# A change to a kernel

A Trainium2 kernel in raw Bass. Each change is traced through the code before it is run; then its result is given, and at the end why.

## The inputs

From the reference program:

~~~python
D_MODEL = 1024
BATCH = 1
SEQ = 1024
DEPTH = 1
DEC_BATCH = 1
DEC_SEQ = 512
PAST_LEN = 128
GRID_W = 64
N_Q_HEADS = 8
N_KV_HEADS = 2
HEAD_DIM = 64
GQA_GROUP = N_Q_HEADS // N_KV_HEADS
ROPE_HALF = HEAD_DIM // 2
ROPE_THETA = 10000.0
Q_BLOCK = 128
N_DN_HEADS = 4
DN_HEAD_DIM = 128
DN_CONV_K = 3
DN_CHUNK = 64
D_FF = 4 * D_MODEL
EPS = 1e-6
ATT_Q = N_Q_HEADS * HEAD_DIM
ATT_KV = N_KV_HEADS * HEAD_DIM
DN_W = N_DN_HEADS * DN_HEAD_DIM
PART_SIZES = [ATT_Q, ATT_KV, ATT_KV, 3 * DN_W, DN_W, 2 * N_DN_HEADS, 2 * N_DN_HEADS, 2 * D_MODEL]
PROJ_WIDTH = sum(PART_SIZES)
SPLIT_IDX = [int(v) for v in np.cumsum(PART_SIZES[:-1])]
kernel_name = "hybrid_gqa_gdn_bidir_encoder"
_drawn_inputs = setup_inputs
def setup_inputs(seed: int = 0) -> dict:
    key = jax.random.key(seed)
    ks = jax.random.split(key, 20)
    f32 = jnp.float32
    def nrm(k, shape, fan_in):
        return jax.random.normal(k, shape, f32) * fan_in ** -0.5
    def gain(k, shape):
        return 1.0 + 0.05 * jax.random.normal(k, shape, f32)
    dt = jnp.exp(jax.random.uniform(ks[8], (DEPTH, 2, N_DN_HEADS), f32,
                                    minval=math.log(1e-3), maxval=math.log(1e-1)))
    return {
        "x_prompt": jax.random.normal(ks[0], (BATCH, SEQ, D_MODEL), f32),
        "x_sample": jax.random.normal(ks[1], (DEC_BATCH, DEC_SEQ, D_MODEL), f32),
        "ln1_pre_g": gain(ks[2], (DEPTH, D_MODEL)),
        "w_in": nrm(ks[3], (DEPTH, D_MODEL, PROJ_WIDTH), D_MODEL),
        "attn_q_norm_g": gain(ks[4], (DEPTH, HEAD_DIM)),
        "attn_k_norm_g": gain(ks[5], (DEPTH, HEAD_DIM)),
        "dn_conv_w": nrm(ks[6], (DEPTH, DN_CONV_K, 3 * DN_W), DN_CONV_K),
        "dn_A_log": jnp.log(jax.random.uniform(ks[7], (DEPTH, 2, N_DN_HEADS), f32, minval=1.0, maxval=16.0)),
        "dn_dt_bias": dt + jnp.log(-jnp.expm1(-dt)),
        "dn_out_norm_g": gain(ks[9], (DEPTH, DN_HEAD_DIM)),
        "w_attn_branch": nrm(ks[10], (DEPTH, ATT_Q, D_MODEL), ATT_Q),
        "w_dn_branch": nrm(ks[11], (DEPTH, DN_W, D_MODEL), DN_W),
        "w_out": nrm(ks[12], (DEPTH, D_MODEL, D_MODEL), D_MODEL),
        "ln1_post_g": gain(ks[13], (DEPTH, D_MODEL)),
        "ln2_pre_g": gain(ks[14], (DEPTH, D_MODEL)),
        "w_ff_in": nrm(ks[15], (DEPTH, D_MODEL, D_FF), D_MODEL),
        "w_ff_out": nrm(ks[16], (DEPTH, D_FF, D_MODEL), D_FF),
        "ln2_post_g": gain(ks[17], (DEPTH, D_MODEL)),
    }
def setup_inputs(seed=0):
    import zlib
    import numpy as np
    out = dict(_drawn_inputs(seed))
    spreads = {}
    factors = {'attn_q_norm_g': 8.0, 'attn_k_norm_g': 8.0}
    for name, (base, spread) in spreads.items():
        noise = np.random.default_rng([zlib.crc32(name.encode()), seed]).standard_normal(out[name].shape)
        drawn = base * np.exp(spread * noise) if base else spread * noise
        out[name] = __import__('jax').numpy.asarray(drawn.astype(out[name].dtype))
    for name, factor in factors.items():
        out[name] = (out[name] * factor).astype(out[name].dtype)
    return out
~~~

## The kernel

This version passes the check below. Parts that the changes do not touch are left out, as marked.

~~~python
from contextlib import ExitStack
import concourse.bass as bass
from concourse import mybir
import numpy as np
F32 = mybir.dt.float32
F32R = mybir.dt.float32r
ACT = mybir.ActivationFunctionType
ALU = mybir.AluOpType
AX = mybir.AxisListType
P = 128
D = 1024
KD = D // P
T0, T1 = 1024, 512
TOK = T0 + T1
NT = TOK // P
# ... lines 16 to 18 left out
NQH, NKVH, HD = 8, 2, 64
NH, DH = 4, 128
# ... lines 21 to 29 left out
def f32(ap):
    return ap.bitcast(F32)
def along(ap, axis, n):
    a = ap.unsqueeze(axis)
    shape = list(a.shape)
    shape[axis] = n
    return a.to_broadcast(shape)
# ... lines 37 to 43 left out
    def sb(self, name, shape, dt=F32):
        return self.ctx.enter_context(self.nc.sbuf_tensor(name, shape, dt))
# ... lines 46 to 56 left out
def split_matmuls(pe, out, pairs, n_k, ahead_of_k=None):
    for k in range(n_k):
        if ahead_of_k:
            ahead_of_k(k)
        for first, (wi, xi) in enumerate(((0, 2), (0, 3), (1, 2))):
            for g, bank in enumerate(out):
                ops = pairs(k, g)
                mm = pe.matmul(bank, ops[wi], ops[xi], start=(k == 0 and first == 0),
# ... lines 65 to 68 left out
def ahead(eng, n, stage1, stage2, early=None):
    def first(u, t):
# ... lines 71 to 85 left out
def project(nc, io):
    with ExitStack() as ctx:
# ... lines 88 to 92 left out
        ident = c.sb("ident_a", [P, P])
# ... lines 94 to 106 left out
        xn_done, xt_done, hi_done, lo_done = (c.sem(n) for n in ("xn_done", "xt_done", "hi_done", "lo_done"))
# ... lines 108 to 117 left out
        def tiles(eng, body, kinds=("plain", "conv", "silu", "ba", "gate"), start=0):
# ... lines 119 to 134 left out
        def _(sp):
            sp.dma_start(gain[:], io["ln1_pre_g"][0].partition_broadcast(P)).then_inc(const_in, 16)
            sp.dma_start(ident[:], io["ident"]).then_inc(const_in, 16)
# ... lines 138 to 151 left out
        def _(pool):
# ... lines 153 to 163 left out
            def split(u, n, kind, col, dst, row):
# ... lines 165 to 168 left out
                pool.tensor_tensor(wlo[:, u], raw[:, u], f32(whi[:, u]), ALU.subtract).then_inc(w_ready[u], 1)
            tiles(pool, split)
        @block.tensor
        def _(pe):
# ... lines 173 to 175 left out
            with pe.Fori(0, NT // 2) as i:
                for u in range(2):
                    t = i * 2 + u
                    pe.wait_ge(xn_done, t + 3)
                    for half in range(2):
                        pe.wait_ge(lo_done, t * 2 + (half + 1))
                        for k in range(4):
                            tr = pe.transpose(xps[:, half, k * P:(k + 1) * P], xn[u][:, (4 * half + k) * P:(4 * half + k + 1) * P], ident[:])
                        tr.then_inc(xt_done, 1)
            pe.wait_ge(lo_done, 2 * NT + 2)
# ... lines 186 to 193 left out
        def _(act):
# ... lines 195 to 197 left out
            def square(u, t):
                act.wait_ge(x_in[u], uses(u, t, 16))
                act.activation(acc[:, u, 0:2].rearrange("p g t -> p (g t)"), xt[:, u, :], ACT.Square, accum_out=stat[:, u, 0:1]).then_inc(ss_done, 1)
            def copy_hi(u, t):
                for half in range(2):
                    act.wait_ge(xt_done, t * 2 + (half + 1))
                    act.activation(ht_hi[:, 4 * half:4 * half + 4, bass.ds(t * P, P)],
                                   xps[:, half].rearrange("p (k t) -> p k t", k=4), ACT.Copy).then_inc(hi_done, 1)
            ahead(act, NT, square, copy_hi)
            def evacuate(u, n, kind, col, dst, row):
# ... lines 208 to 210 left out
                if kind in ("plain", "ba", "conv", "silu"):
                    act.activation(stage[:, u], banks, ACT.Copy).then_inc(acc_used[u], 1)
# ... lines 213 to 232 left out
        def _(dve):
            for u in range(2):
                dve.sem_inc(silu_done[u], 1)
            dve.sem_inc(lo_done, 2)
# ... lines 237 to 241 left out
            def subtract_hi(u, t):
                for half in range(2):
                    dve.wait_ge(hi_done, t * 2 + (half + 1))
                    out = ht_lo[:, 4 * half:4 * half + 4, bass.ds(t * P, P)]
                    hi = f32(ht_hi[:, 4 * half:4 * half + 4, bass.ds(t * P, P)])
                    dve.tensor_tensor(out, xps[:, half].rearrange("p (k t) -> p k t", k=4), hi, ALU.subtract).then_inc(lo_done, 1)
# ... lines 248 to 270 left out
def prepare(nc, io):
    B = 3
    NQK = NQH + NKVH
    QK = NQK * HD
    with ExitStack() as ctx:
# ... lines 276 to 285 left out
        q_split = c.sb("q_split", [P, B, NQH, 2, HD], F32R)
# ... lines 287 to 292 left out
        qt = c.sb("q_t", [P, B, NQH, P])
        kt = c.sb("k_t", [P, B, 2 * NKVH, P])
        ba = c.sb("ba_tok", [P, NT, 4 * NH])
        gain = c.sb("qk_gain", [P, NQK, HD])
        ident = c.sb("ident_b", [P, P])
# ... lines 298 to 309 left out
        def pipeline(eng, turn, scale, finish):
            turn(0, 0, 0)
            with eng.Fori(0, NT // B - 1) as i:
                for u in range(B):
                    scale(u, i * B + u, i)
                    turn((u + 1) % B, i * B + u + 1, i + (u + 1) // B)
                    finish(u, i * B + u, i)
            for t in range(NT - B, NT):
                scale(t % B, t, t // B)
                if t + 1 < NT:
                    turn((t + 1) % B, t + 1, (t + 1) // B)
# ... lines 321 to 323 left out
        with nc.Block("prepare") as block:
            @block.sync
            def _(sp):
                for dst, src in ((gain[:, 0], "attn_q_norm_g"), (gain[:, NQH], "attn_k_norm_g")):
                    sp.dma_start(dst, io[src][0].partition_broadcast(P)).then_inc(s["const_in"], 16)
                sp.dma_start(ident[:], io["ident"]).then_inc(s["const_in"], 16)
# ... lines 330 to 332 left out
                def load(u, t, turned=None):
                    tok = bass.ds(t * P, P)
                    if turned is not None:
                        sp.wait_ge(s["dn_turned"], turned)
# ... lines 337 to 339 left out
                def store(u, t):
# ... lines 341 to 343 left out
                    sp.dma_start(io["k_s"][:, :, tok].rearrange("h p t -> p h t"), kt[:, u]).then_inc(stored[u], 16)
# ... lines 345 to 351 left out
                with sp.Fori(0, NT // B - 1) as i:
# ... lines 353 to 360 left out
            def _(pe):
                pe.sem_inc(s["dn_turned"], B)
                pe.wait_ge(s["const_in"], 80)
                def turn(u, t, n):
                    pe.wait_ge(tile_in[u], n * 64 + 64)
                    pe.wait_ge(s["qkv_copied"], t + 1)
                    pe.wait_ge(s["v_lo_done"], t + 1)
                    for k in range(6):
                        pe.transpose(ps[:, k // 4, (k % 4) * P:(k % 4 + 1) * P], feat[:, u, k], ident[:])
                    pe.transpose(ps[:, 1, 256:256 + 4 * NH], feat_ba[:, u], ident[0:4 * NH, 0:4 * NH]).then_inc(s["qkv_turned"], 1)
                    pe.wait_ge(s["dn_copied"], t + 1)
                    pe.wait_ge(s["dn_scaled"], t + 1)
                    for k in range(16):
                        tr = pe.transpose(ps[:, 2 + k // 4, (k % 4) * P:(k % 4 + 1) * P], feat[:, u, 6 + k], ident[:])
                    tr.then_inc(s["dn_turned"], 1)
                def finish(u, t, n):
# ... lines 377 to 382 left out
                    for g, src in enumerate(sources):
# ... lines 384 to 386 left out
                        for k in range(4):
                            tr = pe.transpose(ps[:, 6 + g % 2, k * P:(k + 1) * P], src[:, k], ident[:])
                        tr.then_inc(s["back_turned"], 1)
                pipeline(pe, turn, none, finish)
            @block.scalar
            def _(act):
# ... lines 393 to 397 left out
                def turn(u, t, n):
                    act.wait_ge(s["qkv_turned"], t + 1)
                    act.wait_ge(stored[u], n * 64 + 64)
                    act.activation(qk[:, u, 0:NQH], ps[:, 0].rearrange("p (n d) -> p n d", d=HD), ACT.Copy)
                    act.activation(qk[:, u, NQH:NQK], ps[:, 1, 0:P].rearrange("p (n d) -> p n d", d=HD), ACT.Copy)
                    act.activation(v_split[:, u, :, 0], ps[:, 1, P:2 * P].rearrange("p (n d) -> p n d", d=HD), ACT.Copy)
                    act.activation(ba[:, bass.ds(t, 1), :].rearrange("p a n -> p (a n)"), ps[:, 1, 256:256 + 4 * NH], ACT.Copy).then_inc(s["qkv_copied"], 1)
                    act.wait_ge(s["qkv_copied"], t + 2)
                    act.activation(qk_sq[:, u], qk[:, u], ACT.Square).then_inc(s["qk_squared"], 1)
                    act.wait_ge(s["dn_turned"], t + (B + 1))
                    act.activation(dn_sq[:, u], ps[:, 2:4].rearrange("p b (n d) -> p (b n) d", d=DH), ACT.Square).then_inc(s["dn_squared"], 1)
                    act.activation(pack[:, u, V_TOK], ps[:, 4], ACT.Copy)
                    act.activation(pack[:, u, Z_TOK], ps[:, 5], ACT.Copy).then_inc(s["dn_copied"], 1)
                def finish(u, t, n):
                    targets = [pack[:, u, Q_T].rearrange("p (h d) -> p h d", h=NH),
                               pack[:, u, K_T].rearrange("p (h d) -> p h d", h=NH), qt[:, u, 0:4], qt[:, u, 4:8], kt[:, u]]
                    for g, dst in enumerate(targets):
                        act.wait_ge(s["back_turned"], t * 5 + (g + 1))
                        act.activation(dst, ps[:, 6 + g % 2].rearrange("p (n d) -> p n d", n=4), ACT.Copy).then_inc(s["back_copied"], 1)
                pipeline(act, turn, none, finish)
                BETA, G, X, E, L, R = range(6)
                act.activation(gates[:, BETA], ba[:, :, 0:2 * NH], ACT.Sigmoid).then_inc(s["gate_step"], 1)
                act.activation(alog[:, 1], alog[:, 0], ACT.Exp).then_inc(s["gate_step"], 1)
                act.wait_ge(s["x_done"], 1)
                act.activation(gates[:, E], gates[:, X], ACT.Abs).then_inc(s["gate_step"], 1)
                act.wait_ge(s["gate_step"], 3)
                act.activation(gates[:, L], gates[:, E], ACT.Exp, scale=-1.0).then_inc(s["gate_step"], 1)
                act.wait_ge(s["gate_step"], 4)
                act.activation(gates[:, E], gates[:, L], ACT.Ln, bias=one[:]).then_inc(s["gate_step"], 1)
# ... lines 427 to 430 left out
            def _(dve):
# ... lines 432 to 434 left out
                def turn(u, t, n):
                    dve.wait_ge(s["qkv_copied"], t + 2)
                    dve.tensor_tensor(v_split[:, u, :, 1], ps[:, 1, P:2 * P].rearrange("p (n d) -> p n d", d=HD),
                                      f32(v_split[:, u, :, 0]), ALU.subtract).then_inc(s["v_lo_done"], 1)
                    dve.wait_ge(s["qk_squared"], t + 1)
                    dve.tensor_reduce(rstd[:, u, 0], qk_sq[:, u], AX.X, ALU.add).then_inc(s["qk_summed"], 1)
                    dve.wait_ge(s["qk_summed"], t + 1)
                    dve.tensor_scalar(rstd[:, u, 0], rstd[:, u, 0], 1.0 / HD, EPS, ALU.mult, ALU.add).then_inc(s["qk_mean"], 1)
                    dve.wait_ge(s["dn_squared"], t + 1)
                    dve.tensor_reduce(dn_rs[:, u, 0], dn_sq[:, u], AX.X, ALU.add).then_inc(s["dn_summed"], 1)
                    dve.wait_ge(s["dn_summed"], t + 1)
                    dve.tensor_scalar(dn_rs[:, u, 0, 0:NH], dn_rs[:, u, 0, 0:NH], DH, DH * EPS, ALU.mult, ALU.add)
                    dve.tensor_scalar(dn_rs[:, u, 0, NH:2 * NH], dn_rs[:, u, 0, NH:2 * NH], EPS, None, ALU.add).then_inc(s["dn_mean"], 1)
                def scale(u, t, n):
                    dve.wait_ge(s["qk_rms"], t + 1)
                    dve.tensor_tensor(qk[:, u], qk[:, u], along(rstd[:, u, 1], 2, HD), ALU.mult).then_inc(s["qk_scaled"], 1)
                    dve.wait_ge(s["dn_rs_done"], t + 1)
                    dve.tensor_tensor(dn_q[:, u].rearrange("p (h d) -> p h d", h=NH), ps[:, 2].rearrange("p (h d) -> p h d", h=NH),
                                      along(dn_rs[:, u, 1, 0:NH], 2, DH), ALU.mult)
                    dve.tensor_tensor(pack[:, u, K_TOK].rearrange("p (h d) -> p h d", h=NH), ps[:, 3].rearrange("p (h d) -> p h d", h=NH),
                                      along(dn_rs[:, u, 1, NH:2 * NH], 2, DH), ALU.mult).then_inc(s["dn_scaled"], 1)
                def finish(u, t, n):
                    dve.wait_ge(s["qk_gained"], t + 1)
                    dve.tensor_tensor(rot_a[:, u], qk_g[:, u], along(rope[:, bass.ds(t, 1), 0].rearrange("p a d -> p (a d)"), 1, NQK),
# ... lines 459 to 463 left out
                    k_rot = along(rot_a[:, u, NQH:NQK], 2, 2)
                    dve.tensor_copy(q_split[:, u, :, 0], rot_a[:, u, 0:NQH])
                    dve.tensor_copy(k_split[:, u, :, 0], k_rot).then_inc(s["rot_step"], 1)
                    dve.wait_ge(s["rot_step"], t * 3 + 3)
                    dve.tensor_tensor(q_split[:, u, :, 1], rot_a[:, u, 0:NQH], f32(q_split[:, u, :, 0]), ALU.subtract)
                    dve.tensor_tensor(k_split[:, u, :, 1], k_rot, f32(k_split[:, u, :, 0]), ALU.subtract).then_inc(s["split_done"], 1)
                pipeline(dve, turn, scale, finish)
            @block.gpsimd
            def _(pool):
# ... lines 473 to 476 left out
                for h in range(1, NQH):
                    pool.tensor_copy(gain[:, h], gain[:, 0])
                pool.tensor_copy(gain[:, NQH + 1], gain[:, NQH]).then_inc(s["const_done"], 1)
                pool.wait_ge(s["const_done"], 1)
                pool.tensor_scalar(gain[:, 0:NQH], gain[:, 0:NQH], HD ** -0.5, None, ALU.mult).then_inc(s["const_done"], 1)
                pool.wait_ge(s["const_done"], 2)
                def turn(u, t, n):
                    pool.wait_ge(s["qk_mean"], t + 1)
                    pool.tensor_tensor(rstd[:, u, 1], rstd[:, u, 0], mhalf[:], ALU.pow).then_inc(s["qk_rms"], 1)
                    pool.wait_ge(s["dn_mean"], t + 1)
                    pool.tensor_tensor(dn_rs[:, u, 1], dn_rs[:, u, 0], mhalf[:, 0:2 * NH], ALU.pow).then_inc(s["dn_rs_done"], 1)
                def scale(u, t, n):
                    pool.wait_ge(s["qk_scaled"], t + 1)
                    pool.tensor_tensor(qk_g[:, u], qk[:, u], gain[:], ALU.mult).then_inc(s["qk_gained"], 1)
                    pool.wait_ge(s["qk_gained"], t + 1)
                    x = qk_g[:, u].rearrange("p n (h r j) -> p n h r j", h=2, r=2)
                    y = rot_b[:, u].rearrange("p n (h r j) -> p n h r j", h=2, r=2)
                    sin = rope[:, bass.ds(t, 1), 1].rearrange("p a (h r j) -> p (a h) r j", h=2, r=2)
                    for r in range(2):
                        op = pool.tensor_tensor(y[:, :, :, r], x[:, :, :, 1 - r], along(sin[:, :, r], 1, NQK), ALU.mult)
                    op.then_inc(s["rot_b_done"], 1)
                pipeline(pool, turn, scale, none)
                BETA, G, X, E, L, R = range(6)
                pool.wait_ge(s["qkv_copied"], NT + 1)
                pool.tensor_tensor(gates[:, X], ba[:, :, 2 * NH:4 * NH], along(dtb[:], 1, NT), ALU.add).then_inc(s["x_done"], 1)
                pool.wait_ge(s["x_done"], 1)
                pool.tensor_scalar(gates[:, R], gates[:, X], 0.0, None, ALU.max).then_inc(s["x_done"], 1)
                pool.wait_ge(s["gate_step"], 5)
                pool.wait_ge(s["x_done"], 2)
                pool.tensor_tensor(gates[:, R], gates[:, R], gates[:, E], ALU.add).then_inc(s["x_done"], 1)
                pool.tensor_scalar(alog[:, 1], alog[:, 1], -1.0, None, ALU.mult).then_inc(s["x_done"], 1)
                pool.wait_ge(s["x_done"], 4)
                pool.tensor_tensor(gates[:, G], gates[:, R], along(alog[:, 1], 1, NT), ALU.mult).then_inc(s["x_done"], 1)
    end_phase(nc, c)
def attend(nc, io):
    GROUPS = [(0, 0, T0 // P), (4, 0, T0 // P), (T0 // P, T0 // P, T1 // P)]
    NGR = 2 * len(GROUPS)
    group = [(u, *g) for u in range(2) for g in GROUPS]
# ... lines 515 to 528 stand in the diff
        o_feat = c.sb("o_feat", [P, 2, 512])
        o_tok = c.sb("o_tok", [P, 2, 4, P])
        attn = c.sb("attn_tok", [P, NT, NQH, HD])
        ident = c.sb("ident_c", [P, P])
        score_ps = c.ps("score_ps", [P, 2, 2, 512])
        turn_ps = c.ps("turn_ps", [P, 2, 512])
        out_ps = c.ps("out_ps", [P, 2, 512])
        head_in, head_used = c.sems2("head_in"), c.sems2("head_used")
# ... lines 537 to 563 stand in the diff
                sp.dma_start(ident[:], io["ident"]).then_inc(s["ident_in"], 16)
                with sp.Fori(0, NKVH) as kv:
                    with sp.Fori(0, 2) as pair:
                        for u in range(2):
                            sp.wait_ge(head_used[u], kv * 2 + pair + 1)
                            sp.dma_start(f32(q[:, u]), io["q_s"][bass.ds(kv * 4 + pair * 2 + u, 1)].rearrange("a p t -> p (a t)")).then_inc(head_in[u], 16)
                            sp.dma_start(f32(k[:, u]), io["k_s"][bass.ds(kv * 2, 2)].rearrange("a p t -> p a t")).then_inc(head_in[u], 16)
                            sp.dma_start(f32(v[:, u]), io["v_s"][bass.ds(kv, 1)].rearrange("a p t d -> p (a t) d")).then_inc(head_in[u], 16)
                sp.wait_ge(s["o_added"], 4 * NGR + 2)
                sp.dma_start(io["at_s"], attn[:].rearrange("p t h d -> p (t h d)")).then_inc(s["stored"], 16)
                sp.wait_ge(s["stored"], 16)
            @block.tensor
# ... lines 576 to 667 stand in the diff
                with pool.Fori(0, NQH // 2) as it:
                    for n in range(NGR):
                        u, q0, k0, nk = group[n]
                        pool.wait_ge(s["o_scaled"], it * NGR + (n + 3))
                        pool.tensor_tensor(attn[:, q0:q0 + 4, bass.ds(it * 2 + u, 1), :].rearrange("p t a d -> p t (a d)"),
                                           o_tok[:, n % 2, :, 0:HD], o_tok[:, n % 2, :, HD:P], ALU.add).then_inc(s["o_added"], 1)
    end_phase(nc, c)
LEVELS = [2 ** n for n in range(1, 7)]
FWD, BWD = range(2)
def deltanet(nc, io):
    NM = 3 + len(LEVELS)
    INCL, STRICT, NEG_M1 = range(3)
    EGC, TAIL, TOTAL = range(3)
    K_TOK, V_TOK, K_T, Q_T = range(4)
    NL = len(LEVELS)
    with ExitStack() as ctx:
        c = Core(nc, ctx, "deltanet")
        masks = c.sb("masks", [P, 2, NM, P])
        ident = c.sb("ident_d", [P, P])
        ones = c.sb("ones_d", [P, P])
        bg = c.sb("bg", [P, 2, NT, 2 * NH])
        pack = c.sb("pack_in", [P, 2, 2, 4, DNW])
        out = c.sb("dn_out", [P, 2, 2, DNW])
        def work(name):
            return c.sb(name, [P, 2, NH, P])
        def work2(name):
            return c.sb(name, [P, 2, 2, NH, P])
        g_cut, decay, decay_m, decay_b = (work(n) for n in ("g_cut", "decay", "decay_m", "decay_b"))
        low_t, qk_d, r = (work2(n) for n in ("low_t", "qk_d", "r_inv"))
        t_inv, x_m, k_dec, z, v_new, state, q_state = (work(n) for n in ("t_inv", "x_m", "k_dec", "z_in", "v_new", "state", "q_state"))
        small = c.sb("beta_g", [P, 2, 2, 2, NH])
        exps = c.sb("g_exps", [P, 2, 2, 3, NH])
        neg_egc = c.sb("neg_egc", [P, 2, 2, NH])
        ps = c.ps("dn_ps", [P, 2, 4, 512])
        BA, BB, BC, BD = range(4)
        names = ("small_done", "cut_done", "sums_mm", "sums_exp", "gates_mm", "exp_done", "decay_m_done", "decay_b_done", "neg_done", "kk_mm", "qk_mm",
                 "low_done", "qk_done", "r_masked", "r_init", "r_turned", "turned", "t_init", "t_upd", "r_upd", "r_final", "x_mm", "x_done", "tx_mm",
# ... lines 705 to 709 left out
        def steps(eng, stages, before=None):
# ... lines 711 to 721 left out
            for q, (base, n) in enumerate(SEQS):
                if before and q:
                    before(q, base)
                with eng.Fori(0, n // 2 - 1) as i:
# ... lines 726 to 729 left out
        with nc.Block("deltanet") as block:
            @block.sync
            def _(sp):
                sp.dma_start(masks[:].rearrange("p a m j -> p (a m j)"), io["masks"]).then_inc(const_in, 16)
                sp.dma_start(ident[:], io["ident"]).then_inc(const_in, 16)
# ... lines 735 to 747 left out
            def _(pe):
# ... lines 749 to 752 left out
                def heads(dst, lhs, rhs):
                    for h in range(NH):
                        mm = pe.matmul(dst[:, h * P:(h + 1) * P], lhs(h), rhs(h), start=True, stop=True)
                    return mm
                def block_of(a, d, p, which):
                    return lambda h: a[:, d, p, which, h * P:(h + 1) * P]
                def gate_sums(d, p, g, tile, q):
                    pe.wait_ge(s["small_done"][d], g + 1)
                    if not isinstance(g, int) or g:
                        pe.wait_ge(s["q_state_done"][d], g)
                    for n, lhs in enumerate((masks[:, d, INCL], masks[:, d, STRICT], ones[:])):
                        mm = pe.matmul(ps[:, d, BD, n * NH:(n + 1) * NH], lhs, small[:, d, p, 1], start=True, stop=True)
                    mm.then_inc(s["sums_mm"][d], 1)
# ... lines 766 to 776 left out
                def turn(d, src):
                    for h in range(NH):
                        tr = pe.transpose(ps[:, d, BA, h * P:(h + 1) * P], src[:, h], ident[:])
                    return tr
                def turn_r(d, p, g, tile, q):
                    pe.wait_ge(s["r_init"][d], g + 1)
                    turn(d, r[:, d, p]).then_inc(s["r_turned"][d], 1)
                def grow_x(n):
                    def stage(d, p, g, tile, q):
# ... lines 786 to 788 left out
                        else:
                            pe.wait_ge(s["t_upd"][d], g * (NL - 1) + n)
                            turn(d, t_inv[:, d]).then_inc(s["turned"][d], 1)
# ... lines 792 to 803 left out
                def state_products(d, p, g, tile, q):
                    pe.wait_ge(s["qk_done"][d], NT if isinstance(g, int) and g == NT - 1 else g + 2)
# ... lines 806 to 813 left out
                def new_products(d, p, g, tile, q):
# ... lines 815 to 817 left out
                    pe.wait_ge(s["t_init"][d], NT if isinstance(g, int) and g == NT - 1 else g + 2)
# ... lines 819 to 831 left out
            def _(act):
                for d in range(2):
                    act.sem_inc(s["q_state_done"][d], 1)
                def exp_sums(d, p, g, tile, q):
                    act.wait_ge(s["sums_mm"][d], g + 1)
                    act.activation(exps[:, d, p].rearrange("p a h -> p (a h)"), ps[:, d, BD, 0:3 * NH], ACT.Exp).then_inc(s["sums_exp"][d], 1)
                def exp_decay(d, p, g, tile, q):
                    act.wait_ge(s["gates_mm"][d], g + 1)
                    act.activation(decay[:, d].rearrange("p h t -> p (h t)"), ps[:, d, BD], ACT.Exp).then_inc(s["exp_done"][d], 1)
                def first_t(d, p, g, tile, q):
                    act.wait_ge(s["r_turned"][d], g + 1)
                    act.activation(t_inv[:, d].rearrange("p h t -> p (h t)"), ps[:, d, BA], ACT.Copy).then_inc(s["t_init"][d], 1)
                def copy_turned(n):
                    def stage(d, p, g, tile, q):
                        act.wait_ge(s["turned"][d], g * (NL - 1) + n)
                        act.activation(r[:, d, p].rearrange("p h t -> p (h t)"), ps[:, d, BA], ACT.Copy).then_inc(s["r_upd"][d], 1)
                    return stage
                def scale_q_state(d, p, g, tile, q):
                    act.wait_ge(s["qs_mm"][d], g + 1)
                    for h in range(NH):
                        op = act.activation(q_state[:, d, h], ps[:, d, BD, h * P:(h + 1) * P], ACT.Copy, scale=exps[:, d, p, EGC, h:h + 1])
# ... lines 853 to 856 left out
            def _(dve):
# ... lines 858 to 867 left out
                def mask_x(n):
                    def stage(d, p, g, tile, q):
                        dve.wait_ge(s["x_mm"][d], g * NL + (n + 1))
                        dve.tensor_tensor(x_m[:, d], ps[:, d, BB].rearrange("p (h t) -> p h t", h=NH), along(masks[:, d, 3 + n], 1, NH),
                                          ALU.mult).then_inc(s["x_done"][d], 1)
                    return stage
                def subtract(n):
                    def stage(d, p, g, tile, q):
                        dve.wait_ge(s["tx_mm"][d], g * NL + (n + 1))
                        dst, done = (t_inv[:, d], "t_upd") if n < NL - 1 else (r[:, d, p], "r_final")
                        dve.tensor_tensor(dst, dst, ps[:, d, BC].rearrange("p (h t) -> p h t", h=NH), ALU.subtract).then_inc(s[done][d], 1)
# ... lines 879 to 886 left out
                def make_v_new(d, p, g, tile, q):
                    dve.wait_ge(s["y_mm"][d], g + 1)
                    dve.tensor_tensor(v_new[:, d], ps[:, d, BC].rearrange("p (h t) -> p h t", h=NH), along(small[:, d, p, 0], 2, P),
# ... lines 890 to 901 left out
                for n in range(NL):
# ... lines 903 to 905 left out
                    stages.append((subtract(n), False))
                steps(dve, stages + [(f, False) for f in (make_z, make_v_new, update_state, outputs)])
            @block.gpsimd
            def _(pool):
# ... lines 910 to 919 left out
                def cut_gates(d, p, g, tile, q):
                    pool.wait_ge(s["small_done"][d], g + 1)
                    pool.tensor_tensor(g_cut[:, d], along(masks[:, d, STRICT], 1, NH), along(small[:, d, p, 1], 2, P), ALU.mult).then_inc(s["cut_done"][d], 1)
                def mask_decay(d, p, g, tile, q):
                    pool.wait_ge(s["exp_done"][d], g + 1)
                    pool.tensor_tensor(decay_m[:, d], decay[:, d], along(masks[:, d, INCL], 1, NH), ALU.mult).then_inc(s["decay_m_done"][d], 1)
                    pool.wait_ge(s["decay_m_done"][d], g + 1)
                    pool.tensor_tensor(decay_b[:, d], decay_m[:, d], along(small[:, d, p, 0], 2, P), ALU.mult).then_inc(s["decay_b_done"][d], 1)
                def first_r(d, p, g, tile, q):
                    pool.wait_ge(s["low_done"][d], g + 1)
                    pool.tensor_tensor(r[:, d, p], low_t[:, d, p], along(masks[:, d, NEG_M1], 1, NH), ALU.mult).then_inc(s["r_masked"][d], 1)
                    pool.wait_ge(s["r_masked"][d], g + 1)
                    pool.tensor_tensor(r[:, d, p], r[:, d, p], along(ident[:], 1, NH), ALU.add).then_inc(s["r_init"][d], 1)
                def decay_keys(d, p, g, tile, q):
                    pool.wait_ge(pack_in[d][p], uses(p, g, 16))
                    pool.wait_ge(s["ktv_mm"][d], g + 2)
                    pool.tensor_tensor(k_dec[:, d], pack[:, d, p, K_TOK].rearrange("p (h t) -> p h t", h=NH), along(exps[:, d, p, TAIL], 2, P),
                                       ALU.mult).then_inc(s["k_dec_done"][d], 1)
                    pool.tensor_scalar(neg_egc[:, d, p], exps[:, d, p, EGC], -1.0, None, ALU.mult).then_inc(s["neg_done"][d], 1)
                def scale_state(d, p, g, tile, q):
                    pool.wait_ge(s["qs_mm"][d], g + 1)
                    pool.tensor_tensor(state[:, d], state[:, d], along(exps[:, d, p, TOTAL], 2, P), ALU.mult).then_inc(s["state_scaled"][d], 1)
                steps(pool, [(cut_gates, True), (mask_decay, True), (decay_keys, False), (first_r, True), (scale_state, False)], clear_state)
    end_phase(nc, c)
def merge(nc, io):
    KB = NQH * HD // P
    with ExitStack() as ctx:
# ... lines 947 to 957 left out
        ident = c.sb("ident_e", [P, P])
# ... lines 959 to 963 left out
        turn_ps = c.ps("branch_turn", [P, 2, 512])
# ... lines 965 to 971 left out
        with nc.Block("merge") as block:
            @block.sync
            def _(sp):
                sp.dma_start(gain[:], io["dn_out_norm_g"][0].partition_broadcast(P)).then_inc(s["const_in"], 16)
                sp.dma_start(ident[:], io["ident"]).then_inc(s["const_in"], 16)
# ... lines 977 to 984 left out
                with sp.Fori(0, NT // 2) as i:
                    for u in range(2):
# ... lines 987 to 990 left out
                        sp.wait_ge(s["turned"], i * 2 + (u + 1))
# ... lines 992 to 1002 left out
            def _(pool):
# ... lines 1004 to 1008 left out
                def root(u, t):
# ... lines 1010 to 1015 left out
                    pool.tensor_tensor(zh, zh, along(gain[:], 1, NH), ALU.mult).then_inc(s["gained"], 1)
                ahead(pool, NT, root, lambda u, t: None)
                def split(u, i):
# ... lines 1019 to 1022 left out
                    pool.tensor_tensor(wlo[:, u], raw[:, u], f32(whi[:, u]), ALU.subtract).then_inc(w_ready[u], 1)
# ... lines 1024 to 1027 left out
            def _(pe):
                for u in range(2):
                    pe.sem_inc(acc_done[u], 2)
                pe.sem_inc(s["turned"], 2)
                pe.wait_ge(s["const_in"], 32)
                with pe.Fori(0, NT // 2) as i:
                    for u in range(2):
                        t = i * 2 + u
                        pe.wait_ge(s["lo_done"], t + 2)
# ... lines 1037 to 1040 left out
                        for k in range(KB):
                            tr = pe.transpose(turn_ps[:, 1, k * P:(k + 1) * P], osum[:, u, k], ident[:])
                        tr.then_inc(s["turned"], 1)
                pe.wait_ge(s["lo_done"], NT + 2)
# ... lines 1045 to 1053 left out
            def _(act):
# ... lines 1055 to 1059 left out
                def copy_hi(u, t):
                    act.wait_ge(s["turned"], t + 3)
                    act.activation(x_hi[:, :, :, bass.ds(t * P, P)].rearrange("p b k t -> p (b k) t"),
                                   turn_ps[:].rearrange("p b (k t) -> p (b k) t", k=KB), ACT.Copy).then_inc(s["hi_done"], 1)
# ... lines 1064 to 1072 left out
            def _(dve):
                dve.sem_inc(s["lo_done"], 2)
# ... lines 1075 to 1077 left out
                def sum_directions(u, t):
                    dve.wait_ge(dirs_in[u], uses(u, t, 32))
                    dve.wait_ge(s["turned"], t + 1)
                    dve.tensor_tensor(osum[:, u].rearrange("p h d -> p (h d)"), dirs[:, u, 0], dirs[:, u, 1], ALU.add).then_inc(s["summed"], 1)
                    dve.wait_ge(s["squared"], t + 1)
                    dve.tensor_reduce(stat[:, u, 0], osq[:, u], AX.X, ALU.add).then_inc(s["reduced"], 1)
                def norm_and_gate(u, t):
                    dve.wait_ge(s["rstd_done"], t + 1)
                    dve.tensor_tensor(osum[:, u], osum[:, u], along(stat[:, u, 2], 2, DH), ALU.mult).then_inc(s["normed"], 1)
# ... lines 1087 to 1108 left out
def mix_out(nc, io):
    with ExitStack() as ctx:
# ... lines 1111 to 1125 left out
        ident = c.sb("ident_f", [P, P])
        acc = c.ps("mix_ps", [P, 2, 2, 512])
        turn_ps = c.ps("h_turn", [P, 2, 2, 512])
# ... lines 1129 to 1132 left out
        with nc.Block("mix_out") as block:
# ... lines 1134 to 1168 left out
            def _(pe):
                pe.wait_ge(s["const_in"], 48)
                def products(u, t):
                    pe.wait_ge(s["m_lo"], t + 1)
                    pe.wait_ge(s["post_normed"], t + 1)
                    for k in range(KD):
                        if isinstance(t, int) and t == 0:
                            pe.wait_ge(s["w_lo"], k + 1)
                        for first, (x, w) in enumerate(((mhi, whi), (mhi, wlo), (mlo, whi))):
                            for b in range(2):
                                mm = pe.matmul(acc[:, u, b], x[:, u, k], w[:, k, b * 512:(b + 1) * 512], start=k == 0 and first == 0,
                                               stop=k == KD - 1 and first == 2)
                    mm.then_inc(s["products"], 1)
                def turn(u, t):
                    pe.wait_ge(s["pre_normed"], t + 1)
                    pe.wait_ge(s["copied"], t + 1)
                    for k in range(KD):
                        tr = pe.transpose(turn_ps[:, u, k // 4, (k % 4) * P:(k % 4 + 1) * P], hn[:, u, k * P:(k + 1) * P], ident[:])
                    tr.then_inc(s["turned"], 1)
# ... lines 1188 to 1312 left out
def ff_out(nc, io):
    KF = DFF // P
# ... lines 1315 to 1317 left out
    WK, HK = UNIT // HC, UNIT // P
    PARTS = KF // WK
    UNITS = PARTS + 4 * NT
# ... lines 1321 to 1325 left out
    ARRIVED = []
# ... lines 1327 to 1329 left out
    with ExitStack() as ctx:
# ... lines 1331 to 1353 left out
        def ring(eng, w_unit, h_unit, done):
            def opening(half):
                for kind, n in OPENING[half]:
                    first = half * UNITS + ARRIVED[half][kind, n] - (1 if kind == "w" else 2)
# ... lines 1358 to 1381 left out
        with nc.Block("ff_out") as block:
            @block.sync
            def _(sp):
# ... lines 1385 to 1388 left out
                def load_hidden(half, t, kh, part, chunk, r, unit):
                    sp.wait_ge(s["lo_done"], unit + 1)
                    k0 = kh * KF // 2 + part * HK
# ... lines 1392 to 1404 left out
            def _(pe):
                pe.sem_inc(s["products"], 2)
                def products(u, t, kh, parts=None, passed=False):
                    for n in range(kh * MID, (kh + 1) * MID):
                        if parts:
                            pe.wait_ge(s["lo_done"], parts[n] + RING)
                        for w in range(WK * n, WK * (n + 1)):
                            k = w - kh * KF // 2
                            for first, (x, y) in enumerate(((hhi, whi), (hhi, wlo), (hlo, whi))):
                                mm = pe.matmul(acc[:, bank(u, t)], x[:, (t if opens(t) else kh), k], y[:, w], start=w == 0 and first == 0,
# ... lines 1415 to 1427 left out
                for half in range(2):
# ... lines 1429 to 1435 left out
                    last = NT // 2 if half else NT // 2 - 1
# ... lines 1437 to 1477 left out
                dve.sem_inc(s["lo_done"], RING)
# ... lines 1479 to 1550 left out
~~~

## The check

Each version is built for the chip and then run in the instruction-level simulator with its race detector on. The run must end, and the outputs must be finite and agree with the reference within bounds. A version can fail by a data race, a semaphore race, a deadlock, NaN or inf, wrong values, a read of memory that it has not written, or a refusal by the build. The simulator fills memory that was never written with NaN and refuses most reads of bytes that still belong to an earlier tile.

## Change 1, to the kernel above

~~~diff
--- before.py
+++ after.py
@@ -515,14 +515,17 @@
     TILES = 4 * NGR
     first_key = [sum(g[3] for g in group[:n]) for n in range(NGR + 1)]
     KEYS = first_key[NGR]
+    key_tile = [(n, kt) for n in range(NGR) for kt in range(group[n][3])]
+    TURNS = NQH // 2
+    LAG = 2
     with ExitStack() as ctx:
         c = Core(nc, ctx, "attend")
         q = c.sb("q_head", [P, 2, TOK], F32R)
         k = c.sb("k_head", [P, 2, 2, TOK], F32R)
         v = c.sb("v_head", [P, 2, NT, P], F32R)
         probs = c.sb("probs", [P, 2, 4, T0])
-        turned_hi = c.sb("probs_hi", [P, 2, 512], F32R)
-        turned_lo = c.sb("probs_lo", [P, 2, 512], F32R)
+        turned_hi = c.sb("probs_hi", [P, 4, 512], F32R)
+        turned_lo = c.sb("probs_lo", [P, 4, 512], F32R)
         neg_max = c.sb("neg_max", [P, 2, 4])
         row_sum = c.sb("row_sum", [P, 3, 4])
         inv_sum = c.sb("inv_sum", [P, 2, 4])
@@ -537,27 +540,32 @@
         names = ("ident_in", "scored", "maxed", "expd", "turned", "hi_done", "lo_done", "pv_done", "o_copied", "o_turned",
                  "inverted", "o_scaled", "o_added", "stored")
         s = {n: c.sem(n) for n in names}
-        def schedule(score, keys, copy_out, turn_out, scale_out, lead=0):
-            def do(f, *a):
+        def schedule(eng, score, keys, copy_out, turn_out, scale_out, lead=0, flush=None):
+            outs = (copy_out, turn_out, scale_out)
+            def turn(it, first, last):
+                for n in range(NGR):
+                    per = group[n][3] // 4
+                    for j in range(4):
+                        x = 4 * n + 4 + j + lead
+                        for i in range(per):
+                            if keys:
+                                keys(it, first_key[n] + j * per + i)
+                            if i == 0 and score and not (last and x >= TILES):
+                                score(it, x)
+                        if j and outs[j - 1] and not (first and n == 0):
+                            outs[j - 1](it, n - 1)
+            if score:
+                for x in range(4 + lead):
+                    score(0, x)
+            turn(0, True, False)
+            with eng.Fori(1, TURNS - 1) as it:
+                turn(it, False, False)
+            turn(TURNS - 1, False, True)
+            if flush:
+                flush()
+            for f in outs:
                 if f:
-                    f(*a)
-            def score_at(x):
-                if x < TILES:
-                    do(score, x // 4, x % 4)
-            for x in range(lead):
-                score_at(x)
-            for j in range(4):
-                score_at(j + lead)
-            for n in range(NGR):
-                per = group[n][3] // 4
-                for j in range(4):
-                    score_at(4 * n + 4 + j + lead)
-                    for kt in range(j * per, (j + 1) * per):
-                        do(keys, n, kt)
-                    if n and j < 3:
-                        do((copy_out, turn_out, scale_out)[j], n - 1)
-            for f in (copy_out, turn_out, scale_out):
-                do(f, NGR - 1)
+                    f(TURNS - 1, NGR - 1)
         with nc.Block("attend") as block:
             @block.sync
             def _(sp):
@@ -576,92 +584,89 @@
             def _(pe):
                 for u in range(2):
                     pe.sem_inc(head_used[u], 1)
-                pe.sem_inc(s["pv_done"], 2)
+                pe.sem_inc(s["pv_done"], 4)
                 pe.wait_ge(s["ident_in"], 16)
-                with pe.Fori(0, NQH // 2) as it:
-                    def score(n, j):
-                        u, q0, k0, nk = group[n]
-                        if n % 3 == 0 and j == 0:
-                            pe.wait_ge(head_in[u], it * 48 + 48)
-                        pe.wait_ge(s["expd"], it * TILES + (4 * n + j + 1))
-                        for b in range(nk // 4):
-                            for half in range(2):
-                                mm = pe.matmul(score_ps[:, j % 2, b], q[:, u, (q0 + j) * P:(q0 + j + 1) * P],
-                                               k[:, u, half, (k0 + 4 * b) * P:(k0 + 4 * b + 4) * P], start=half == 0, stop=half == 1)
-                        mm.then_inc(s["scored"], 1)
-                    def product(n, kt):
-                        u, q0, k0, nk = group[n]
-                        m = first_key[n] + kt
-                        pe.wait_ge(s["lo_done"], it * KEYS + (m + 3))
-                        if kt == 0:
-                            pe.wait_ge(s["o_scaled"], it * NGR + (n + 1))
-                        for half, x in enumerate((turned_hi, turned_lo)):
-                            mm = pe.matmul(out_ps[:, n % 2], v[:, u, k0 + kt], x[:, m % 2], start=kt == 0 and half == 0,
-                                           stop=kt == nk - 1 and half == 1)
-                        mm.then_inc(s["pv_done"], 1)
-                        if n % 3 == 2 and kt == nk - 1:
-                            pe.wait_ge(s["pv_done"], it * KEYS + (m + 3))
-                            pe.sem_inc(head_used[u], 1)
-                    def keys(n, kt):
-                        u, q0, k0, nk = group[n]
-                        m = first_key[n] + kt
-                        if kt == 0:
-                            pe.wait_ge(s["expd"], it * TILES + (4 * n + 6))
-                        pe.wait_ge(s["lo_done"], it * KEYS + (m + 1))
-                        for j in range(4):
-                            tr = pe.transpose(turn_ps[:, m % 2, j * P:(j + 1) * P], probs[:, n % 2, j, kt * P:(kt + 1) * P], ident[:])
-                        tr.then_inc(s["turned"], 1)
-                        if kt:
-                            product(n, kt - 1)
-                        if kt == nk - 1:
-                            product(n, kt)
-                    def turn_out(n):
-                        pe.wait_ge(s["o_copied"], it * NGR + (n + 1))
-                        for j in range(4):
-                            tr = pe.transpose(out_ps[:, n % 2, j * P:(j + 1) * P], o_feat[:, n % 2, j * P:(j + 1) * P], ident[:])
-                        tr.then_inc(s["o_turned"], 1)
-                    schedule(score, keys, None, turn_out, None, lead=1)
+                def score(it, x):
+                    j = x % 4
+                    u, q0, k0, nk = group[x // 4 % NGR]
+                    if x % 12 == 0:
+                        pe.wait_ge(head_in[u], it * 48 + (96 if x >= TILES else 48))
+                    pe.wait_ge(s["expd"], it * TILES + (x + 1))
+                    for b in range(nk // 4):
+                        for half in range(2):
+                            mm = pe.matmul(score_ps[:, j % 2, b], q[:, u, (q0 + j) * P:(q0 + j + 1) * P],
+                                           k[:, u, half, (k0 + 4 * b) * P:(k0 + 4 * b + 4) * P], start=half == 0, stop=half == 1)
+                    mm.then_inc(s["scored"], 1)
+                def product(it, m):
+                    n, kt = key_tile[m]
+                    u, q0, k0, nk = group[n]
+                    pe.wait_ge(s["lo_done"], it * KEYS + (m + 3))
+                    if m >= 0 and kt == 0:
+                        pe.wait_ge(s["o_scaled"], it * NGR + (n + 1))
+                    for half, x in enumerate((turned_hi, turned_lo)):
+                        mm = pe.matmul(out_ps[:, n % 2], v[:, u, k0 + kt], x[:, m % 4], start=kt == 0 and half == 0,
+                                       stop=kt == nk - 1 and half == 1)
+                    mm.then_inc(s["pv_done"], 1)
+                    if n % 3 == 2 and kt == nk - 1:
+                        pe.wait_ge(s["pv_done"], it * KEYS + (m + 5))
+                        pe.sem_inc(head_used[u], 1)
+                def keys(it, m):
+                    n, kt = key_tile[m]
+                    if kt == 0:
+                        pe.wait_ge(s["expd"], it * TILES + (4 * n + 6))
+                    pe.wait_ge(s["lo_done"], it * KEYS + (m + 1))
+                    for j in range(4):
+                        tr = pe.transpose(turn_ps[:, m % 2, j * P:(j + 1) * P], probs[:, n % 2, j, kt * P:(kt + 1) * P], ident[:])
+                    tr.then_inc(s["turned"], 1)
+                    if m >= LAG or not isinstance(it, int) or it:
+                        product(it, m - LAG)
+                def flush():
+                    for m in range(KEYS - LAG, KEYS):
+                        product(TURNS - 1, m)
+                def turn_out(it, n):
+                    pe.wait_ge(s["o_copied"], it * NGR + (n + 1))
+                    for j in range(4):
+                        tr = pe.transpose(out_ps[:, n % 2, j * P:(j + 1) * P], o_feat[:, n % 2, j * P:(j + 1) * P], ident[:])
+                    tr.then_inc(s["o_turned"], 1)
+                schedule(pe, score, keys, None, turn_out, None, lead=1, flush=flush)
             @block.scalar
             def _(act):
                 act.sem_inc(s["expd"], 2)
-                with act.Fori(0, NQH // 2) as it:
-                    def score(n, j):
-                        u, q0, k0, nk = group[n]
-                        act.wait_ge(s["maxed"], it * TILES + (4 * n + j + 1))
-                        act.activation(probs[:, n % 2, j, 0:nk * P], score_ps[:, j % 2, 0:nk // 4].rearrange("p b t -> p (b t)"), ACT.Exp,
-                                       bias=neg_max[:, n % 2, j:j + 1], accum_out=row_sum[:, n % 3, j:j + 1]).then_inc(s["expd"], 1)
-                    def keys(n, kt):
-                        m = first_key[n] + kt
-                        act.wait_ge(s["turned"], it * KEYS + (m + 1))
-                        act.wait_ge(s["pv_done"], it * KEYS + (m + 1))
-                        act.activation(turned_hi[:, m % 2], turn_ps[:, m % 2], ACT.Copy).then_inc(s["hi_done"], 1)
-                    def copy_out(n):
-                        act.wait_ge(s["pv_done"], it * KEYS + (first_key[n + 1] + 2))
-                        act.activation(o_feat[:, n % 2], out_ps[:, n % 2], ACT.Copy).then_inc(s["o_copied"], 1)
-                    schedule(score, keys, copy_out, None, None)
+                def score(it, x):
+                    n, j = x // 4, x % 4
+                    nk = group[n % NGR][3]
+                    act.wait_ge(s["maxed"], it * TILES + (x + 1))
+                    act.activation(probs[:, n % 2, j, 0:nk * P], score_ps[:, j % 2, 0:nk // 4].rearrange("p b t -> p (b t)"), ACT.Exp,
+                                   bias=neg_max[:, n % 2, j:j + 1], accum_out=row_sum[:, n % 3, j:j + 1]).then_inc(s["expd"], 1)
+                def keys(it, m):
+                    act.wait_ge(s["turned"], it * KEYS + (m + 1))
+                    act.wait_ge(s["pv_done"], it * KEYS + (m + 1))
+                    act.activation(turned_hi[:, m % 4], turn_ps[:, m % 2], ACT.Copy).then_inc(s["hi_done"], 1)
+                def copy_out(it, n):
+                    act.wait_ge(s["pv_done"], it * KEYS + (first_key[n + 1] + 4))
+                    act.activation(o_feat[:, n % 2], out_ps[:, n % 2], ACT.Copy).then_inc(s["o_copied"], 1)
+                schedule(act, score, keys, copy_out, None, None)
             @block.vector
             def _(dve):
                 dve.sem_inc(s["lo_done"], 2)
                 dve.sem_inc(s["o_scaled"], 2)
-                with dve.Fori(0, NQH // 2) as it:
-                    def score(n, j):
-                        u, q0, k0, nk = group[n]
-                        dve.wait_ge(s["scored"], it * TILES + (4 * n + j + 1))
-                        dve.tensor_reduce(neg_max[:, n % 2, j:j + 1], score_ps[:, j % 2, 0:nk // 4].rearrange("p b t -> p (b t)"),
-                                          AX.X, ALU.max, negate=True).then_inc(s["maxed"], 1)
-                    def keys(n, kt):
-                        m = first_key[n] + kt
-                        dve.wait_ge(s["hi_done"], it * KEYS + (m + 1))
-                        dve.tensor_tensor(turned_lo[:, m % 2], turn_ps[:, m % 2], f32(turned_hi[:, m % 2]), ALU.subtract).then_inc(s["lo_done"], 1)
-                    def scale_out(n):
-                        dve.wait_ge(s["expd"], it * TILES + (4 * n + 6))
-                        dve.reciprocal(inv_sum[:, n % 2], row_sum[:, n % 3]).then_inc(s["inverted"], 1)
-                        dve.wait_ge(s["inverted"], it * NGR + (n + 1))
-                        dve.wait_ge(s["o_turned"], it * NGR + (n + 1))
-                        dve.wait_ge(s["o_added"], it * NGR + (n + 1))
-                        dve.tensor_tensor(o_tok[:, n % 2], out_ps[:, n % 2].rearrange("p (j d) -> p j d", j=4),
-                                          along(inv_sum[:, n % 2], 2, P), ALU.mult).then_inc(s["o_scaled"], 1)
-                    schedule(score, keys, None, None, scale_out, lead=1)
+                def score(it, x):
+                    n, j = x // 4, x % 4
+                    dve.wait_ge(s["scored"], it * TILES + (x + 1))
+                    dve.tensor_reduce(neg_max[:, n % 2, j:j + 1], score_ps[:, j % 2, 0:group[n % NGR][3] // 4].rearrange("p b t -> p (b t)"),
+                                      AX.X, ALU.max, negate=True).then_inc(s["maxed"], 1)
+                def keys(it, m):
+                    dve.wait_ge(s["hi_done"], it * KEYS + (m + 1))
+                    dve.tensor_tensor(turned_lo[:, m % 4], turn_ps[:, m % 2], f32(turned_hi[:, m % 4]), ALU.subtract).then_inc(s["lo_done"], 1)
+                def scale_out(it, n):
+                    dve.wait_ge(s["expd"], it * TILES + (4 * n + 6))
+                    dve.reciprocal(inv_sum[:, n % 2], row_sum[:, n % 3]).then_inc(s["inverted"], 1)
+                    dve.wait_ge(s["inverted"], it * NGR + (n + 1))
+                    dve.wait_ge(s["o_turned"], it * NGR + (n + 1))
+                    dve.wait_ge(s["o_added"], it * NGR + (n + 1))
+                    dve.tensor_tensor(o_tok[:, n % 2], out_ps[:, n % 2].rearrange("p (j d) -> p j d", j=4),
+                                      along(inv_sum[:, n % 2], 2, P), ALU.mult).then_inc(s["o_scaled"], 1)
+                schedule(dve, score, keys, None, None, scale_out, lead=1)
             @block.gpsimd
             def _(pool):
                 pool.sem_inc(s["o_added"], 2)
~~~

### Trace

1. The diff in order.
 - Constants: `key_tile` (40 entries), `TURNS = 4`, `LAG = 2`. `turned_hi` and `turned_lo` go from 2 slots to 4.
 - `schedule`: takes the engine, peels the first and last turns, carries scores over turn boundaries. Per `j` it now runs keys, score, more keys, then `outs[j - 1]`. The out steps move from j = 0, 1, 2 to j = 1, 2, 3.
 - PE: `pv_done` preset 4; flat `x` and `m` indices; products lag by two keys; `flush`.
 - ACT: `m % 4` slots; `pv_done` waits offset by 4. DVE: `m % 4` slots; `scale_out` at j = 3. Pool and the sync queue are unchanged.

2. Sizes. nk is 8, 8, 4 twice, so `first_key` = 0, 8, 16, 20, 28, 36, 40; KEYS = 40, TILES = 24, NGR = 6. Growth is 2 × 4096 B per partition. The visible tiles are q 12288, k 24576, v 12288, probs 32768, turned 16384, o_feat 4096, o_tok 4096, attn 24576, ident 512: 131584 B plus small ones, well under the roughly 208 KiB usable.

3. Do the indices stay consistent over turns? 40 is a multiple of 4 and 2; 6 is a multiple of 2 and 3. Negative m: `key_tile[-2]` = (5, 2), slot -2 % 4 = 2 = 38 % 4. `n = -1` gives `out_ps` slot 1 = 5 % 2 and `row_sum` slot 2 = 5 % 3. x = 24 gives group 0, u = 0, and `n % 2` = 0. All match.

4. Slot reuse of `turned_hi`. ACT `keys` waits `pv_done >= it*40 + m + 1`; with preset 4 that means product m-4 is complete, exactly the slot's previous reader. `turned_lo` follows through `hi_done`. Product m waits `lo_done >= it*40 + m + 3`, preset 2, so subtraction m is done; at m = -2 it waits it*40 + 1, which is subtraction 38 of the previous turn. `turn_ps[m % 2]` is rewritten after `lo_done >= m + 1`, that is subtraction m-2. Closed.

5. Heads. x = 12 waits `head_in[1] >= it*48 + 48`; x = 24 waits `head_in[0] >= it*48 + 96`. The release of u = 0 comes at product 19, inside `keys` 21 (n = 3); score 24 is issued at n = 4, j = 3, later. The release of u = 1 comes at product -1, inside `keys` 1 of the next turn, with `pv_done >= it*40 + 4`, every earlier product; score 12 comes at n = 1, j = 3. No cycle arises. The last turn skips x >= 24, and `flush` issues products 38 and 39.

6. `out_ps`. Product with kt = 0 of group n waits `o_scaled >= n + 1`, preset 2, hence scale_out(n-2). `copy_out(n)` waits `first_key[n+1] + 4`, hence the last product of n. For a 4-key group such as n = 2, product 15 is issued in `keys` 17 at j = 1; ACT's `copy_out(1)` comes after its own `keys` 17 there, and PE needs only subtraction 15, so nothing loops. `turn_out` waits `o_copied`, and the DVE read waits `o_turned`. `o_feat` reuse is covered through `o_scaled(n-2)`, which follows `o_turned(n-2)`. Ordered.

7. `probs`. ACT writes group n+1 during turn n, after it has waited `turned` for every key of group n-1, the slot's last reader. `neg_max` reuse follows through `scored`, which follows `expd` of x-2. Both hold.

8. `row_sum[:, n % 3]` has three slots, and its reader moved. ACT writes it through `accum_out=row_sum[:, n % 3, j:j + 1]`; DVE reads it in `dve.reciprocal(inv_sum[:, n % 2], row_sum[:, n % 3])`. Group 3 reuses group 0's slot. Question: is reciprocal(0) ordered before exp of x = 12?
 - Reader: group-step n = 1, j = 3, on DVE. With lead 1, x = 4 + 4 + 3 + 1 = 12. DVE order there: `keys` 14, score 12 (which raises `maxed` to 13), `keys` 15, then `scale_out(0)` with the reciprocal.
 - Writer: ACT at n = 2, j = 0, x = 12: `keys` 16, then `wait_ge(maxed, 13)`, then the Exp that writes `row_sum[:, 0, 0]`.
 - The `maxed` increment that releases it is issued before the reciprocal, so that wait does not cover the read. In the old schedule scale_out(0) stood at j = 2, ahead of score 12 at j = 3, and this same wait did cover it.

9. Does another wait close it? ACT's `keys` 16 waits `turned >= 17` and `pv_done >= 17`.
 - `turned` 17 comes from PE's transposes of key 16, which wait `lo_done >= 17`: subtraction 14, before score 12 on DVE. The kt = 0 wait `expd >= 14` concerns ACT's own tile 11.
 - `pv_done` 17 means product 12, which needs only subtraction 12.
 - PE's first product to wait on scale_out(0) is product 16 (`o_scaled >= 3`), issued inside `keys` 18 after the turned increment of key 18. Key 18 is ACT's at j = 2.
 - `copy_out(0)` and `turn_out(0)` precede scale_out(0) and wait on nothing after it. `head_in[1]` is unrelated.
 So exp 12 and reciprocal(0) have no ordering path. Exp 13 at n = 2, j = 1 follows `keys` 17 on ACT, with `turned` 18 again before product 16, so column 1 is open too. Exp 14 follows `keys` 18, whose `turned` increment still precedes product 16, so column 2 is open as well.

10. Timing on an actual run: DVE after score 12 still waits `hi_done` 16 and subtracts, then needs only its own tiles' `expd`; ACT needs key 16 turned and copied. Real order may often favour the reciprocal, leaving values right, but a race detector looks for the missing path. The Trainium skill (architecture page) says that engines run in parallel and synchronise only through semaphores, so program position across DVE and ACT gives nothing. The same gap recurs for each group that is followed by a third one.

11. Remaining places. `o_tok` uses `o_added >= n + 1`, preset 2, hence n-2; Pool waits `o_scaled >= n + 3`. `inv_sum` is DVE-only with its `inverted` wait. New operands are the same kinds on the same engines.

12. Weighing: counts, slots and deadlock paths close; `row_sum` does not, because moving `scale_out` past DVE's score for x = 4n + 8 removed the only order between the reciprocal's read and ACT's overwrite three groups later. The forecast is a data race on `row_sum`, first at reciprocal(0) against the Exp of tile 12.

Verdict before the run: it fails with a data race (chance of passing: 8 in 100).

### Result

The version failed with a data race.

~~~text
RaceCondition: Single-core race (core 0)
WRITE(row_sum) without proper synchronization with prior op READ(row_sum) which is DVE instruction #322, but this WRITE is only synchronized with DVE instructions through #320.
Prior Instruction I-5078 : DVE Reciprocal wait:S[attend_expd]>=6 out=[dt.float32@inv_sum_set:[[8, 128], [1, 4]]] in=[dt.float32@row_sum_set:[[12, 128], [1, 4]]]  update:S[attend_inverted]++1
Current Instruction I-4414 : ACT Activation wait:S[attend_maxed]>=13 out=[dt.float32@probs_set+4096:[[8192, 128], [1, 1024]], dt.float32@row_sum_set:[[12, 128], [1, 1]]] in=[dt.float32@score_ps_set:[[2048, 128], [1, 1024]], dt.float32@neg_max_set+4:[[8, 128], [1, 1]], 1, 0] func=ActivationFunctionType.Exp  update:S[attend_expd]++1
~~~

## Trying a fix

Steps 8 and 9 found this fault: ACT I-4414, released by `attend_maxed` >= 13, overwrites `row_sum` slot 0 with DVE reciprocal I-5078 (#322) uncovered beyond #320. One slot per group, `NGR` in all, keeps `scale_out` at j = 3 and spans the existing waits.

~~~diff
--- before.py
+++ after.py
@@ -528,5 +528,5 @@
         turned_lo = c.sb("probs_lo", [P, 4, 512], F32R)
         neg_max = c.sb("neg_max", [P, 2, 4])
-        row_sum = c.sb("row_sum", [P, 3, 4])
+        row_sum = c.sb("row_sum", [P, NGR, 4])
         inv_sum = c.sb("inv_sum", [P, 2, 4])
         o_feat = c.sb("o_feat", [P, 2, 512])
@@ -638,5 +638,5 @@
                     act.wait_ge(s["maxed"], it * TILES + (x + 1))
                     act.activation(probs[:, n % 2, j, 0:nk * P], score_ps[:, j % 2, 0:nk // 4].rearrange("p b t -> p (b t)"), ACT.Exp,
-                                   bias=neg_max[:, n % 2, j:j + 1], accum_out=row_sum[:, n % 3, j:j + 1]).then_inc(s["expd"], 1)
+                                   bias=neg_max[:, n % 2, j:j + 1], accum_out=row_sum[:, n % NGR, j:j + 1]).then_inc(s["expd"], 1)
                 def keys(it, m):
                     act.wait_ge(s["turned"], it * KEYS + (m + 1))
@@ -661,5 +661,5 @@
                 def scale_out(it, n):
                     dve.wait_ge(s["expd"], it * TILES + (4 * n + 6))
-                    dve.reciprocal(inv_sum[:, n % 2], row_sum[:, n % 3]).then_inc(s["inverted"], 1)
+                    dve.reciprocal(inv_sum[:, n % 2], row_sum[:, n % NGR]).then_inc(s["inverted"], 1)
                     dve.wait_ge(s["inverted"], it * NGR + (n + 1))
                     dve.wait_ge(s["o_turned"], it * NGR + (n + 1))
~~~

Slot 0 is next written by tile 24. ACT first waits for `turned` of key 36, which PE issues after product 16, and that product waited for `o_scaled` of group 0, after its reciprocal. Every group n has the same path to group n + 6. Indices -1 and 6 map to slots 5 and 0. Growth is 48 bytes per partition and no count changes. The remaining risk is a second race that the first one hid; the other slot reuses close on recount. Chance of passing: 90 in 100.

The patched version passed the check.

The pass confirms that `NGR` slots leave the existing waits sufficient and that no second fault was hidden behind the first; the patched version was not run on a chip. The patch cures the fault: the next writer of a slot is now ordered after its reader. It adds no wait, keeps `scale_out` at j = 3 and gives up only 48 bytes per partition. The three edits were tested together.

## Why change 1 failed

The rule is the code's semaphore arithmetic: a wait for a compute instruction's increment covers the compute that the incrementing engine issued up to that instruction, and what that engine had itself waited for by then. The skill adds that engines synchronise only through semaphores. Before change 1, `scale_out(0)` ran at j = 2, before score 12 at j = 3, so the same `maxed` wait covered the read.

On a chip a late reciprocal would divide the outputs of group 0's first query tile (j = 0) by another group's sum; whether timing permits it was not run.

The trace in hindsight. Steps 8 and 9 decided it, with the right cause.

Step 9 is false in "column 1 is open too" and "column 2 is open as well": Exp 13 waits `maxed >= 14`, raised by DVE score 13 at n = 2, j = 0, after the reciprocal; Exp 14 waits on score 14, later still. Only column 0 is open.

Step 12's "x = 4n + 8" holds only with n as the schedule's loop index, where `scale_out(n - 1)` is issued; counted by the group being scaled, `scale_out(n)` stands at n + 1, j = 3, after score 4n + 12.

The failing run confirms the missing path that step 9 found; it does not show whether the timing of step 10 ever gives wrong values. The patched version, with the same waits, clears the slots, heads and PSUM reuse of steps 3 to 7 in simulation. No step rested on left-out lines.

To carry over. When a schedule change moves a buffer's reader later on its engine, recheck, column by column, whether the next writer of that slot still waits, directly or through another engine, for an increment that comes after the read; if it does not, more slots or another wait can restore the order.
